# A change to a kernel

A Trainium2 kernel in raw Bass. Each change is traced through the code before it is run; then its result is given, and at the end why.

## The inputs

From the reference program:

~~~python
D_MODEL = 2048
BATCH = 1
SEQ = 256
DEPTH = 1
N_META = 16
D_ATTN = D_MODEL // 2
N_HEADS_SB = 16
HEAD_DIM_SB = D_ATTN // N_HEADS_SB
D_POOL = D_MODEL // 4
POOL_WINDOWS = (2, 4, 8, 16)
N_POOL_GROUPS = len(POOL_WINDOWS)
POOL_GROUP_DIM = D_POOL // N_POOL_GROUPS
D_CONV = D_MODEL // 4
CONV_WIDTH = 31
D_MIX = D_ATTN + D_POOL + D_CONV
D_IN_PROJ = 3 * D_ATTN + D_POOL + 2 * D_CONV
D_FF = ((8 * D_MODEL + 3 * 256 - 1) // (3 * 256)) * 256
BLOCK_Q = 128
EPS = 1e-6
kernel_name = "hybrid_stickbreak_pool_conformer_trunk"
_drawn_inputs = setup_inputs
def setup_inputs(seed: int = 0) -> dict:
    key = jax.random.key(seed)
    ks = jax.random.split(key, 20)
    f32 = jnp.float32
    def nrm(k, shape, scale):
        return jax.random.normal(k, shape, f32) * scale
    def gain(k, shape):
        return 1.0 + 0.05 * jax.random.normal(k, shape, f32)
    return {
        "x": nrm(ks[0], (BATCH, SEQ, D_MODEL), 1.0),
        "meta_tokens": nrm(ks[1], (N_META, D_MODEL), 1.0),
        "pre_mix_g": gain(ks[2], (DEPTH, D_MODEL)),
        "w_in": nrm(ks[3], (DEPTH, D_MODEL, D_IN_PROJ), D_MODEL ** -0.5),
        "w_pool": nrm(ks[4], (DEPTH, N_POOL_GROUPS, POOL_GROUP_DIM, POOL_GROUP_DIM), POOL_GROUP_DIM ** -0.5),
        "pool_scale": gain(ks[5], (DEPTH, D_POOL)),
        "w_dw": nrm(ks[6], (DEPTH, CONV_WIDTH, D_CONV), CONV_WIDTH ** -0.5),
        "b_dw": nrm(ks[7], (DEPTH, D_CONV), 0.02),
        "conv_ln_g": gain(ks[8], (DEPTH, D_CONV)),
        "conv_ln_b": nrm(ks[9], (DEPTH, D_CONV), 0.02),
        "w_pw": nrm(ks[10], (DEPTH, D_CONV, D_CONV), D_CONV ** -0.5),
        "mix_out_g": gain(ks[11], (DEPTH, D_MIX)),
        "w_out": nrm(ks[12], (DEPTH, D_MIX, D_MODEL), D_MIX ** -0.5),
        "post_mix_g": gain(ks[13], (DEPTH, D_MODEL)),
        "pre_ffn_g": gain(ks[14], (DEPTH, D_MODEL)),
        "w_gate": nrm(ks[15], (DEPTH, D_MODEL, D_FF), D_MODEL ** -0.5),
        "w_up": nrm(ks[16], (DEPTH, D_MODEL, D_FF), D_MODEL ** -0.5),
        "w_down": nrm(ks[17], (DEPTH, D_FF, D_MODEL), D_FF ** -0.5),
        "post_ffn_g": gain(ks[18], (DEPTH, D_MODEL)),
    }
def setup_inputs(seed=0):
    import zlib
    import numpy as np
    out = dict(_drawn_inputs(seed))
    spreads = {}
    factors = {'pool_scale': 2.684, 'b_dw': 3.513, 'conv_ln_b': 7.02}
    for name, (base, spread) in spreads.items():
        noise = np.random.default_rng([zlib.crc32(name.encode()), seed]).standard_normal(out[name].shape)
        drawn = base * np.exp(spread * noise) if base else spread * noise
        out[name] = __import__('jax').numpy.asarray(drawn.astype(out[name].dtype))
    for name, factor in factors.items():
        out[name] = (out[name] * factor).astype(out[name].dtype)
    return out
~~~

## The kernel

This version passes the check below. Parts that the changes do not touch are left out, as marked.

~~~python
from contextlib import ExitStack
import concourse.bass as bass
from concourse import mybir
F32 = mybir.dt.float32
F32R = mybir.dt.float32r
ALU = mybir.AluOpType
ACT = mybir.ActivationFunctionType
AX = mybir.AxisListType
P = 128
EPS = 1e-6
NEG = -1e30
WSLOTS = 4
CK = 4
BLK = 256
DCOLS = 512
LAG = 3
WARM_LOAD, WARM_SUM, WARM_ROWS, WARM_FFN = 9, 5, 19, 23
def build_trunk(nc, x, meta, pre_mix_g, w_in, w_pool, pool_scale, w_dw, b_dw, conv_ln_g, conv_ln_b, w_pw,
                mix_out_g, w_out, post_mix_g, pre_ffn_g, w_gate, w_up, w_down, post_ffn_g, out):
    _, SEQ, D = x.shape
    META = meta.shape[0]
    TOK = META + SEQ
    NQ = SEQ // P
    KT = D // P
    TAPS, DC = w_dw.shape[1], w_dw.shape[2]
    NPG, PG = w_pool.shape[1], w_pool.shape[2]
    DP = NPG * PG
    DA = D - DP - DC
    DH = 64
# ... lines 30 to 34 left out
    GROUPS = DA // BLK
    HPG = BLK // DH
    assert NQ == 2 and P < TOK - P and TOK <= KPAD and PG == P
# ... lines 38 to 41 left out
    Q_OUT = Q_ATT + GROUPS * PER_G
    FIRST = 5
    NOB = D // BLK
# ... lines 45 to 47 left out
    DN = D // DCOLS
# ... lines 49 to 51 left out
    def pair_at(n):
        g, h = n // HPG, n % HPG
        if g == GROUPS - 1:
            return Q_OUT + 1 + 4 * (h // 2)
        return SC + PER_G * g + 1 + 4 * (h // 2)
    NH = GROUPS * HPG
# ... lines 58 to 60 left out
    VT_AT = {SC + PER_G * g - 1: g for g in range(GROUPS)}
# ... lines 62 to 72 left out
    HALF, QUART = D // 2, D // 4
    MSEG = P // META
    XBANKS = 6
# ... lines 76 to 84 left out
    SIDE_G = DN_OUT = D // DCOLS
    OUT_G = 2 * DN_OUT
# ... lines 87 to 89 left out
    OUT_PIECES = [[slice(0, D // 2), slice(D // 2, D)],
                  [slice(0, D // 2), slice(D // 2, 3 * D // 4), slice(3 * D // 4, 7 * D // 8), slice(7 * D // 8, D)]]
    LAST = 4
    WIDE = 2 * DCOLS
    DW = D // WIDE
    NFG = FF // DCOLS
    NG = NFG + DW
# ... lines 97 to 101 left out
    BEGIN = [Q_FFN + KT * g for g in range(NFG)] + [Q_DOWN + FT * n for n in range(DW)]
# ... lines 103 to 121 left out
        f, d = min(max(q - Q_FFN, -WSLOTS), NFG * KT - WSLOTS), max(q - Q_DOWN, -WSLOTS)
        if q < Q_FFN:
            return 16 * (q // WSLOTS + 1)
        return 16 * (Q_FFN // WSLOTS) + 32 * (f // WSLOTS + 1) + 16 * (d // WSLOTS + 1)
    with ExitStack() as ctx:
        top = [(nc.sbuf_base + 63) // 64 * 64]
        def place(nbytes):
            at = top[0]
            top[0] += nbytes
            return at
        def sb_at(name, shape, dt, at):
            return nc.alloc_sbuf_tensor_at(name, shape, dt, offset=at)
        CE = CK * BLK
        raw = sb_at("raw", [P, WSLOTS, CE], F32, place(4 * WSLOTS * CE))
        w_hi = sb_at("w_hi", [P, WSLOTS, CE], F32R, place(4 * WSLOTS * CE))
        w_lo = sb_at("w_lo", [P, WSLOTS, CE], F32R, place(4 * WSLOTS * CE))
        a_in = place(4 * KT * 2 * TOK)
        u = sb_at("u", [P, KT, 2, TOK], F32R, a_in)
        uf = sb_at("uf", [P, KT, 2, SEQ], F32R, a_in)
        gmix = sb_at("gmix", [P, D], F32, a_in + 4 * (KT * 2 * TOK - D))
        gbc = sb_at("gbc", [P, D], F32, a_in)
        a_acc, a_sums = a_in + 4 * D, a_in + 4 * D + 4 * NQ * WIDE
        f_acc = [sb_at("f_acc0", [P, NQ, WIDE], F32, a_acc), sb_at("f_acc1", [P, NQ, WIDE], F32, a_sums)]
        IN_U = (a_in + 8 * KT * TOK - a_sums) // (24 * P)
        sums_u = sb_at("sums_u", [P, IN_U, 3, 2, P], F32R, a_sums)
        rows_d = f_acc[0][:, 0, 0:2 * SEQ].rearrange("p (k t) -> p k t", k=2)
        sums_d = f_acc[0][:, 0, 2 * SEQ:2 * SEQ + 4 * P].rearrange("p (s t) -> p s t", s=4)
        a_xt = place(4 * KT * SEQ)
        ysb = sb_at("ysb", [P, NQ, D], F32, a_xt)
        tx = sb_at("tx", [P, 4, DCOLS], F32, a_xt)
        t_lo = sb_at("t_lo", [P, 4, DCOLS], F32R, a_xt)
        t_hi = sb_at("t_hi", [P, 4, DCOLS], F32R, a_xt + 16 * DCOLS)
# ... lines 154 to 159 stand in the diff
        gated = sb_at("gated", [P, NQ, DCOLS], F32, a_y + 4 * KT * SEQ - 8 * DCOLS)
        sums_y = sb_at("sums_y", [P, max(len(SEVEN_U) - IN_U, 1), 3, 2, P], F32R, a_y)
        assert 32 * P * len(SEVEN_F) + 8 * DCOLS <= 4 * KT * SEQ and 24 * P * (len(SEVEN_U) - IN_U) <= 4 * KT * SEQ
        side = sb_at("side", [P, KT * SEQ], F32, a_y)
        a_c = place(4 * 1152)
        cst = sb_at("cst", [P, 1152], F32, a_c)
        cst_r = sb_at("cst_r", [P, 1152], F32R, a_c)
        a_ff = place(4 * FT * 2 * SEQ)
        ffn = sb_at("ffn", [P, FT, 2, SEQ], F32R, a_ff)
        AR = (FT - KT) * 2 * SEQ
        arena = sb_at("arena", [P, AR], F32, a_ff + 4 * KT * 2 * SEQ)
        arena_r = sb_at("arena_r", [P, AR], F32R, a_ff + 4 * KT * 2 * SEQ)
        assert top[0] <= nc.sbuf_usable_end
        def carve(tensor, at, *dims):
            n = 1
            for d in dims:
                n *= d
            ap = tensor[:, at:at + n]
            if len(dims) == 2:
                ap = ap.rearrange("p (a b) -> p a b", a=dims[0])
            if len(dims) == 3:
                ap = ap.rearrange("p (a b c) -> p a b c", a=dims[0], b=dims[1])
            return ap, at + n
        ident, c = carve(cst, 0, P)
        ones, c = carve(cst, c, P)
        NV = 3 * KT + PT + 3 * CT
        NB = NV - KT
        vec, c = carve(cst, c, NV)
        dw, c = carve(cst, c, TAPS * CT)
        eps, c = carve(cst, c, 1)
        ss0, c = carve(cst, c, 3)
        ssx, c = carve(cst, c, NQ, 2)
        ident_r, _ = carve(cst_r, c, P)
        blk, c = carve(cst, c, P)
        r0, c = carve(cst, c, 3)
        ssd, c = carve(cst, c, NQ, DN)
        sst, c = carve(cst, c, NQ)
        rd, c = carve(cst, c, NQ)
        ra, c = carve(cst, c, NQ)
        ssy, c = carve(cst, c, NQ, DN)
        ssr, c = carve(cst, c, NQ)
        r1, c = carve(cst, c, NQ)
        ssh, c = carve(cst, c, NQ)
        r2c, c = carve(cst, c, NQ)
        assert c <= 1152
        V_PRE, V_MIX, V_FFN = 0, KT, 2 * KT
        V_PS, V_BDW = 3 * KT, 3 * KT + PT
        V_LNG, V_LNB = V_BDW + CT, V_BDW + 2 * CT
        wpw, c = carve(side, 0, CT, DC)
        wpl, c = carve(side, c, NPG, PG)
        sq4, c = carve(side, c, CT, SEQ)
        xmt = sq4[:, 0, :].rearrange("p (k t) -> p k t", k=KT)
        xmg = sq4[:, 1, :].rearrange("p (k t) -> p k t", k=KT)
        acc_o, c = carve(side, c, SEQ)
        sq_o, c = carve(side, c, SEQ)
        assert c <= KT * SEQ
        GP = TAPS - 1
        SM = TOK - META + (TOK - P) + (TOK - 2 * P)
        S0, S1, S2 = 0, TOK - META, TOK - META + TOK - P
        glu, c = carve(arena, 0, CT, GP + TOK)
        xsm = arena[:, c:c + D // MSEG]
        cy, c = carve(arena, c, CT, SEQ)
        mf, c = carve(arena, c, CT, SEQ)
        mask, c = carve(arena, c, SM)
        negtri_r, _ = carve(arena_r, c, P)
        negtri, c = carve(arena, c, P)
# ... lines 226 to 244 stand in the diff
        sp_hi, _ = carve(arena_r, c, 2, SM)
        zm, c = carve(arena, c, 2, SM)
        lg, c = carve(arena, c, 2, SM)
        sp_lo, _ = carve(arena_r, c, 2, SM)
        sp, c = carve(arena, c, 2, SM)
        wt, c = carve(arena, c, 4, SM)
        wt = wt.rearrange("p (a b) c -> p a b c", a=2)
        assert c <= AR
        xr, e = carve(arena, over, 3, D)
        assert e <= c
        pu, e = carve(arena, over, PT, TOK)
        pw0, e = carve(arena, e, PT, TOK)
        pw1, e = carve(arena, e, PT, TOK)
        pooled, e = carve(arena, e, PT, SEQ)
        assert e <= c
        yg, e = carve(arena, over, NQ, D)
# ... lines 261 to 266 stand in the diff
        raw_landed = [sem(f"raw_landed{s}") for s in range(WSLOTS)]
        hi_done, lo_done, chunks_used = sem("hi_done"), sem("lo_done"), sem("chunks_used")
        x_landed = [sem(f"x_landed{m}") for m in range(3)]
        grow_landed, vec_landed, sw_landed, gbc_landed, stored = (
            sem("grow_landed"), sem("vec_landed"), sem("sw_landed"), sem("gbc_landed"), sem("stored"))
        const_step, const_ready, pads_ready, pads0, lg_done = (
            sem("const_step"), sem("const_ready"), sem("pads_ready"), sem("pads0"), sem("lg_done"))
        signs_rounded, sp_hi_done, sp_lo_done = sem("signs_rounded"), sem("sp_hi_done"), sem("sp_lo_done")
        ss_dve, ss_act, r0_done, xs_dve, xs_act = (
            sem("ss_dve"), sem("ss_act"), sem("r0_done"), sem("xs_dve"), sem("xs_act"))
        blk_step, ssm_made, meta_turned, meta_kept, meta_done = (
            sem(n) for n in ("blk_step", "ssm_made", "meta_turned", "meta_kept", "meta_done"))
        grow_turned, grow_done, vec_turned, vec_done, u_made, u_hi, u_lo = (
            sem("grow_turned"), sem("grow_done"), sem("vec_turned"), sem("vec_done"), sem("u_made"), sem("u_hi"),
            sem("u_lo"))
        a_kept, gate_sig, glu_done, tap_done = sem("a_kept"), sem("gate_sig"), sem("glu_done"), sem("tap_done")
        pu_kept, pool_step, mix_made, pm_done, ssp_made, rp_done, pn_done, pool_hi, pool_lo = (
            sem("pu_kept"), sem("pool_step"), sem("mix_made"), sem("pm_done"), sem("ssp_made"), sem("rp_done"),
            sem("pn_done"), sem("pool_hi"), sem("pool_lo"))
        lnm_made, ln_cent, ln_sq, lnv_made, ln_r, ln_y, ln_act, pw_made, oc_done, ssc_made, rc_done, cn_done, \
            conv_hi, conv_lo = (sem(n) for n in ("lnm_made", "ln_cent", "ln_sq", "lnv_made", "ln_r", "ln_y", "ln_act",
                                                 "pw_made", "oc_done", "ssc_made", "rc_done", "cn_done",
                                                 "conv_hi", "conv_lo"))
        v_kept, q_kept, k_kept, vt_made, vt_kept = (
            sem("v_kept"), sem("q_kept"), sem("k_kept"), sem("vt_made"), sem("vt_kept"))
        z_made, zm_done, log_step, sp_done, sum_made, lw_done, wt_done, o_made, o_sq, o_hi, o_acc, o_lo = (
            sem(n) for n in ("z_made", "zm_done", "log_step", "sp_done", "sum_made", "lw_done", "wt_done", "o_made",
                             "o_sq", "o_hi", "o_acc", "o_lo"))
        ssa_made, ra_done, part_kept, out_half, y_done, y_sq, yg_done, ssr_done, r1_done = (
            sem(n) for n in ("ssa_made", "ra_done", "part_kept", "out_half", "y_done", "y_sq", "yg_done", "ssr_done",
                             "r1_done"))
        x_again, gmix_landed, tiles_added = sem("x_again"), sem("gmix_landed"), sem("tiles_added")
        rows_done, turned, h2_hi, h2_lo, h2_sq, r2c_done = (
# ... lines 300 to 333 left out
        def _(sp_eng):
            sp_eng.dma_start(xr[:, 2, 0:D // MSEG], meta.rearrange("t (s c) -> (t s) c", s=MSEG)).then_inc(x_landed[2], 16)
# ... lines 336 to 352 left out
            with sp_eng.Fori(0, GROUPS) as g:
# ... lines 354 to 387 left out
        def _(pool):
# ... lines 389 to 398 left out
            pool.affine_select(blk3, blk3, [[-MSEG, META], [0, MSEG]], ALU.is_ge, 0.0, base=0,
                               channel_multiplier=1).then_inc(blk_step, 1)
            pool.wait_ge(blk_step, 2)
            pool.affine_select(blk3, blk3, [[MSEG, META], [0, MSEG]], ALU.is_ge, 0.0, base=MSEG - 1,
                               channel_multiplier=-1).then_inc(blk_step, 1)
            pool.affine_select(ident, ident, [[-1, P]], ALU.not_equal, 1.0, base=0,
                               channel_multiplier=1).then_inc(const_ready, 1)
            pool.affine_select(negtri, negtri, [[-1, P]], ALU.is_ge, 0.0, base=0,
                               channel_multiplier=1).then_inc(const_ready, 1)
            for at, n, base in ((S0, P - META, META), (S1, P, 0), (S2, TOK - 2 * P, 0)):
                pool.affine_select(mask[:, at:at + n], mask[:, at:at + n], [[1, n]], ALU.is_gt, NEG, base=base,
                                   channel_multiplier=-1).then_inc(const_ready, 1)
            at = 0
            for v in (mix_out_g, pre_ffn_g, pool_scale, b_dw, conv_ln_g, conv_ln_b):
                n = v.shape[1] // P
                pool.dma_start(vrow[at:at + n, :], v.rearrange("a (c p) -> (a c) p", p=P)).then_inc(vec_landed, 16)
                at += n
            pool.dma_start(drow[0:TAPS * CT, :], w_dw.rearrange("a w (c p) -> (a w c) p", p=P)).then_inc(vec_landed, 16)
            pool.wait_ge(meta_kept, 1)
            pool.wait_ge(grow_done, 1)
            gains = vec[:, V_PRE:V_PRE + KT].rearrange("p (k a) -> p k a", a=1).to_broadcast([P, KT, META])
            pool.tensor_tensor(xmg, xmt, gains, ALU.mult).then_inc(meta_done, 1)
            pool.wait_ge(meta_done, 1)
            pool.tensor_copy(u[:, :, 0, 0:META], xmg).then_inc(meta_done, 1)
            pool.wait_ge(meta_done, 2)
            pool.tensor_tensor(u[:, :, 1, 0:META], xmg, u[:, :, 0, 0:META].bitcast(F32), ALU.subtract).then_inc(meta_done, 1)
            pool.wait_ge(x_landed[1], 16)
            pool.dma_start(wpl, w_pool.rearrange("a g c d -> c (a g) d")).then_inc(sw_landed, 16)
            pool.dma_start(wpw, w_pw.rearrange("a (c p) n -> p (a c) n", p=P)).then_inc(sw_landed, 16)
            pool.memset(glu[:, :, 0:GP], 0.0).then_inc(pads_ready, 1)
            pool.wait_ge(const_ready, 2)
            pool.tensor_copy(negtri_r, negtri).then_inc(signs_rounded, 1)
            pool.tensor_copy(negones_r, negones).then_inc(signs_rounded, 1)
# ... lines 432 to 437 stand in the diff
            pool.tensor_tensor(sq4[:, 0, :], sq4[:, 0, :], sq4[:, 1, :], ALU.add).then_inc(tiles_added, 1)
# ... lines 439 to 444 stand in the diff
                pool.tensor_tensor(sq4[:, 0, :], sq4[:, 0, :], sq4[:, 1, :], ALU.add).then_inc(tiles_added, 1)
            pool.wait_ge(ssp_made, 1)
            pool.wait_ge(tap_done, TAPS * CT)
            add_tiles(cy, 2)
            pool.wait_ge(ln_sq, 1)
            add_tiles(sq4, 3)
            pool.wait_ge(oc_done, 2)
            add_tiles(sq4, 4)
            pool.wait_ge(ssm_made, 1)
            pool.tensor_copy(ident_r, ident).then_inc(ident_rounded, 1)
        def hi_view(ap):
            return ap.bitcast(F32)
        def x_turned(kt, lo=0, hi=SEQ):
            at = kt // XBANKS % 2 * SEQ
            return ps[:, 2 + kt % XBANKS, at + lo:at + hi]
        @block.scalar
        def _(act):
            def split_hi(q, slot, turn):
                act.wait_ge(raw_landed[slot], landed(q))
                if not isinstance(q, int) or q >= WSLOTS:
                    act.wait_ge(chunks_used, q - WSLOTS + 1)
                act.activation(w_hi[:, slot, :], raw[:, slot, :], ACT.Copy).then_inc(hi_done, 1)
            def split(q):
                split_hi(q, q % WSLOTS, q // WSLOTS)
            step = [0]
            def inv_rms(dst, src, n, done):
                act.activation(dst, src, ACT.Ln, bias=eps[0:dst.shape[0]], scale=1.0 / n).then_inc(log_step, 1)
                step[0] += 1
                act.wait_ge(log_step, step[0])
                act.activation(dst, dst, ACT.Exp, scale=-0.5).then_inc(done, 1)
            act.dma_start(grow[0:KT, :], pre_mix_g.rearrange("a (c p) -> (a c) p", p=P)).then_inc(grow_landed, 16)
            act.preload_act_table_set("natural_log_exp_and_others")
            act.wait_ge(const_step, 6)
            act.wait_ge(x_landed[2], 16)
            act.activation(xsm, xr[:, 2, 0:D // MSEG], ACT.Square, accum_out=ss0[:, 2:3]).then_inc(ss_act, 1)
            act.wait_ge(ssm_made, 1)
            inv_rms(r0[:, 2:3], ps[:, 3, 0:1], D, r0_done)
            act.wait_ge(r0_done, 1)
            act.activation(xsm, xr[:, 2, 0:D // MSEG], ACT.Copy, scale=r0[:, 2:3]).then_inc(xs_act, 1)
# ... lines 484 to 488 left out
            for m in range(NQ):
                act.wait_ge(x_landed[m], 16)
                act.activation(xs[:, m, HALF:D], xr[:, m, HALF:D], ACT.Square, accum_out=ssx[:, m, 1:2]).then_inc(ss_act, 1)
                act.wait_ge(ss_dve, 2 * m + 2)
                inv_rms(r0[:, m:m + 1], ss0[:, m:m + 1], D, r0_done)
            def scaled(m, n):
                cols = slice(n * QUART, (n + 1) * QUART)
                act.activation(xs[:, m, cols], xr[:, m, cols], ACT.Copy, scale=r0[:, m:m + 1]).then_inc(xs_act, 1)
            def input_tiles(kts):
                for kt in kts:
                    act.wait_ge(u_made, kt + 1)
                    act.activation(u[:, kt, 0, META:TOK], x_turned(kt), ACT.Copy,
# ... lines 501 to 534 left out
            def y_squares(n, m):
# ... lines 536 to 538 left out
                act.activation(h2rows[:, NQ - 1, D - DCOLS:D], ysb[:, m, n * DCOLS:(n + 1) * DCOLS], ACT.Square,
                               accum_out=ssy[:, m, n:n + 1]).then_inc(y_sq, 1)
            for q in range(WSLOTS, Q_FFN):
# ... lines 542 to 545 left out
                if q == X_AGAIN:
                    act.wait_ge(o_lo, PAIRS)
                    for m in range(NQ):
                        act.dma_start(xrow[:, m, :], x[0, m * P:(m + 1) * P, :]).then_inc(x_again, 16)
                    act.dma_start(gmix[:, :], post_mix_g.to_broadcast([P, D])).then_inc(gmix_landed, 16)
                if q == VEC_AT + LAG:
                    act.wait_ge(vec_turned, 1)
                    act.copy(vec[:, KT:NV], ps[:, 7, 0:NB]).then_inc(vec_done, 1)
                    act.copy(dw, ps[:, 7, P:P + TAPS * CT]).then_inc(vec_done, 1)
                for i in range(2):
                    if e == Q_CONV + 2 * i * CK + CK - 1:
                        act.wait_ge(chunks_used, e + 1)
                        if i:
                            act.wait_ge(glu_done, 1)
                        act.copy(a_s, ps[:, 0:2, 0:TOK]).then_inc(a_kept, 1)
                    if e == Q_CONV + 2 * i * CK + 2 * CK - 1:
                        act.wait_ge(chunks_used, e + 1)
                        act.activation(sg, ps[:, 2:4, 0:TOK], ACT.Sigmoid).then_inc(gate_sig, 1)
                        act.preload_act_table_set("natural_log_exp_and_others")
                    if e == Q_POOL + (i + 1) * CK - 1:
                        act.wait_ge(chunks_used, e + 1)
                        b = pool_bank[i]
                        act.copy(pu[:, 2 * i:2 * i + 2, :], ps[:, b:b + 2, 0:TOK]).then_inc(pu_kept, 1)
                if Q_ATT <= e < Q_OUT:
                    g, b = (e - Q_ATT) // PER_G, (e - Q_ATT) % PER_G
                    if b % CK == CK - 1:
                        act.wait_ge(chunks_used, e + 1)
                        if b < CK:
                            if g == 1:
                                act.wait_ge(pads_ready, 3)
                            if g >= 2:
                                act.wait_ge(vt_made, g - 1)
                            act.copy(vb[g % 2][:, :, 0:TOK], ps[:, 2:4, 0:TOK]).then_inc(v_kept, 1)
# ... lines 579 to 586 stand in the diff
                            act.copy(kb[g % 2][:, :, 0:TOK], ps[:, 0:2, 0:TOK]).then_inc(k_kept, 1)
                if q - LAG in VT_AT:
                    g = VT_AT[q - LAG]
                    act.wait_ge(vt_made, g + 1)
                    if g >= 2:
                        act.wait_ge(o_made, HPG // 2 * (g - 1))
                    for m in range(2):
                        act.copy(vT[g % 2][:, :, m * P:(m + 1) * P],
                                 ps[:, 5 + m, 0:KPAD].rearrange("p (k d) -> p k d", k=3)).then_inc(vt_kept, 1)
                if q - VALUES - LAG in PAIR_AT:
                    head_pair_out(PAIR_AT[q - VALUES - LAG])
                if q - NEAR in PAIR_AT:
                    soft(PAIR_AT[q - NEAR])
                if q == PE_MIX + LAG:
                    act.wait_ge(mix_made, 1)
                    for g in range(NPG):
                        act.activation(mf[:, g, :], ps[:, 5 + g // 2, (g % 2) * SEQ:(g % 2 + 1) * SEQ], ACT.Copy,
                                       scale=vec[:, V_PS + g:V_PS + g + 1]).then_inc(pm_done, 1)
                    act.wait_ge(pm_done, NPG)
                    act.activation(sq4, mf, ACT.Square).then_inc(pm_done, 1)
                if q == PE_SSP + LAG:
                    act.wait_ge(ssp_made, 1)
                    inv_rms(rside, ps[:, 7, 0:SEQ], DP, rp_done)
                if q == PE_SSP + LAG + 1:
                    act.wait_ge(pn_done, PT)
                    act.copy(ffn[:, DA // P:DA // P + PT, 0, :], mf).then_inc(pool_hi, 1)
                if q == PE_LNM + LAG + 1:
                    act.wait_ge(ln_cent, CT)
                    act.activation(sq4, cy, ACT.Square).then_inc(ln_sq, 1)
                if q == PE_LNV + LAG:
                    act.wait_ge(lnv_made, 1)
                    act.wait_ge(pn_done, PT)
# ... lines 619 to 648 left out
            def mixed_rms(m):
                act.wait_ge(ssr_done, m + 1)
                inv_rms(r1[:, m:m + 1], ssr[:, m:m + 1], D, r1_done)
# ... lines 652 to 729 left out
            for q in range(Q_FFN + 10, END + 4):
                if q < END:
# ... lines 732 to 741 left out
                    if g == 0 and ch == 11:
                        act.wait_ge(h2_sq, NQ)
                        inv_rms(r2c, ssh, D, r2c_done)
# ... lines 745 to 752 left out
                    if g == NFG and ch == 4:
                        act.preload_act_table_set("natural_log_exp_and_others")
                        act.wait_ge(chunks_used, Q_DOWN)
                        act.dma_start(gbc[:, :], post_ffn_g.to_broadcast([P, D])).then_inc(gbc_landed, 16)
# ... lines 757 to 765 left out
            for k, (m, j) in enumerate(QUARTERS):
# ... lines 767 to 771 left out
                if j == 1:
                    act.wait_ge(sst_done, m + 1)
                    inv_rms(rd[:, m:m + 1], sst[:, m:m + 1], D, rd_done)
        @block.vector
        def _(dve):
# ... lines 777 to 791 left out
            def input_tiles(kts):
                for kt in kts:
                    dve.wait_ge(u_hi, kt + 1)
                    dve.scalar_tensor_tensor(u[:, kt, 1, META:TOK], x_turned(kt), vec[:, V_PRE + kt:V_PRE + kt + 1],
                                             hi_view(u[:, kt, 0, META:TOK]), ALU.mult, ALU.subtract).then_inc(u_lo, 1)
# ... lines 797 to 800 left out
            scaled(0, HALF, D)
# ... lines 802 to 842 left out
            def attn_part(n, m):
                cols = slice(n * DCOLS, (n + 1) * DCOLS)
# ... lines 845 to 848 left out
            def gained(n, m):
                cols = slice(n * DCOLS, (n + 1) * DCOLS)
# ... lines 851 to 855 left out
            def rows(m, n):
                cols = slice(n * DCOLS, (n + 1) * DCOLS)
# ... lines 858 to 861 left out
            def first_input_lo(m, *kts):
                for kt in kts:
                    dve.wait_ge(h2_hi, CK * m + kt // 2 * 2 + 2)
                    cols = slice(m * P, (m + 1) * P)
# ... lines 866 to 873 left out
            for q in range(WSLOTS, Q_FFN):
# ... lines 875 to 881 left out
                for i in range(2):
                    if q - 4 == Q_CONV + 2 * i * CK + 2 * CK - 1:
                        dve.wait_ge(a_kept, i + 1)
                        dve.wait_ge(gate_sig, i + 1)
                        dve.tensor_tensor(glu[:, 2 * i:2 * i + 2, GP:GP + TOK], a_s, sg, ALU.mult).then_inc(glu_done, 1)
                for n in TAPS_AT.get(q, ()):
                    w, t = TAP_ORDER[n]
                    if n == 0:
                        dve.wait_ge(vec_done, 2)
                        dve.wait_ge(pads_ready, 1)
# ... lines 892 to 894 left out
                    src = glu[:, t, META + w:META + w + SEQ]
# ... lines 896 to 906 left out
                if q == POOL_AT:
                    dve.wait_ge(pu_kept, 2)
                    src = pu
                    for n in range(NPG):
# ... lines 911 to 913 left out
                        dve.tensor_tensor(dst[:, n:NPG, lo:TOK], src[:, n:NPG, lo:TOK], src[:, n:NPG, lo - d:TOK - d],
                                          ALU.add).then_inc(pool_step, 1)
                        dve.wait_ge(pool_step, 2 * n + 1)
                        dve.scalar_tensor_tensor(pooled[:, n, :], dst[:, n, META:TOK], 1.0 / (2 * d), pu[:, n, META:TOK],
# ... lines 918 to 925 left out
                if q == PE_SSP + LAG + 1:
                    dve.wait_ge(pool_hi, 1)
                    at = DA // P
                    dve.tensor_tensor(ffn[:, at:at + PT, 1, :], mf, hi_view(ffn[:, at:at + PT, 0, :]),
# ... lines 930 to 946 left out
                if q == PE_SSC + LAG + 1:
                    dve.wait_ge(conv_hi, 1)
                    at = (DA + DP) // P
                    dve.tensor_tensor(ffn[:, at:KT, 1, :], mf, hi_view(ffn[:, at:KT, 0, :]),
# ... lines 951 to 1020 left out
            def weight_sums(q, z):
                at = [(q - 1) % WSLOTS, q % WSLOTS]
                b11, b12, b21, b22 = (raw[:, at[k], j * DCOLS:(j + 1) * DCOLS] for k in range(2) for j in range(2))
                for k in range(2):
                    dve.wait_ge(raw_landed[at[k]], landed(q - 1 + k))
# ... lines 1026 to 1101 left out
            def scaled_quarter(g, m, j, k):
# ... lines 1103 to 1106 left out
                cols = slice(j * DCOLS, (j + 1) * DCOLS)
# ... lines 1108 to 1174 left out
        def _(pe):
            def products(q, slot, kts, rhs, outs, first, last, one_bank):
                pe.wait_ge(lo_done, q + 1)
                for k, kt in enumerate(kts):
                    x_hi, x_lo = rhs(kt)
                    for m in range(2):
                        at = slice(k * BLK + m * P, k * BLK + (m + 1) * P)
                        start = first and k == 0
                        pe.matmul(outs[m], w_hi[:, slot, at], x_hi, start=start and not (one_bank and m), stop=False,
                                  skip_group_check=True)
                        pe.matmul(outs[m], w_hi[:, slot, at], x_lo, start=False, stop=False, skip_group_check=True)
                        mm = pe.matmul(outs[m], w_lo[:, slot, at], x_hi, start=False,
                                       stop=last and k == len(kts) - 1, skip_group_check=True)
                mm.then_inc(chunks_used, 1)
            def pairs(q, slot, kts, fresh, bank, first, last):
                pe.wait_ge(lo_done, q + 1)
                for k, kt in enumerate(kts):
                    if fresh:
                        pe.wait_ge(h2_lo, kt + 1)
                    for m in range(2):
                        at = slice(k * BLK + m * P, k * BLK + (m + 1) * P)
                        pe.matmul(ps[:, bank + m, :].rearrange("p (a t) -> p a t", a=2), w_hi[:, slot, at],
                                  u[:, kt, :, 0:SEQ], start=first and k == 0, stop=False, skip_group_check=True)
                        mm = pe.matmul(ps[:, bank + m, 0:SEQ], w_lo[:, slot, at], u[:, kt, 0, 0:SEQ], start=False,
                                       stop=last and k == len(kts) - 1, skip_group_check=True)
                mm.then_inc(chunks_used, 1)
            def normed(kt, lo=0):
                return u[:, kt, 0, lo:TOK], u[:, kt, 1, lo:TOK]
# ... lines 1203 to 1206 left out
            def wide(bank):
                return [ps[:, bank, 0:TOK], ps[:, bank + 1, 0:TOK]]
            def column_sums(dst, srcs, made):
                for n, s in enumerate(srcs):
                    mm = pe.matmul(dst, ones, s, start=n == 0, stop=n == len(srcs) - 1)
                mm.then_inc(made, 1)
# ... lines 1213 to 1226 left out
            for h in range(2):
                mm = pe.transpose(ps[:, 0, SEQ + h * P:SEQ + (h + 1) * P], xsm[:, h * P:(h + 1) * P], ident)
            mm.then_inc(meta_turned, 1)
            keep_warm(WARM_ROWS)
            def turn_rows(m, kts):
                for kt in kts:
# ... lines 1233 to 1247 left out
                    mm = pe.transpose(x_turned(kt, m * P, (m + 1) * P), xs[:, m, kt * P:(kt + 1) * P], ident)
                    if m == 1:
                        mm.then_inc(u_made, 1)
# ... lines 1251 to 1266 left out
            def first_proj(outs):
                for kt in range(KT):
                    q, k = kt // CK, kt % CK
                    if k == 0:
                        pe.wait_ge(lo_done, q + 1)
                    pe.wait_ge(u_lo, kt + 1)
                    x_hi, x_lo = normed(kt)
                    for m in range(2):
                        at = slice(k * BLK + m * P, k * BLK + (m + 1) * P)
                        pe.matmul(outs[m], w_hi[:, q, at], x_hi, start=kt == 0, stop=False, skip_group_check=True)
                        pe.matmul(outs[m], w_hi[:, q, at], x_lo, start=False, stop=False, skip_group_check=True)
                        mm = pe.matmul(outs[m], w_lo[:, q, at], x_hi, start=False, stop=kt == KT - 1,
                                       skip_group_check=True)
                    if k == CK - 1:
                        mm.then_inc(chunks_used, 1)
                        for m, kts in LATER.get(q, ()):
                            turn_rows(m, kts)
            def proj(q0, outs, one_bank=False, lo=0):
                for s in range(CK):
                    early_work(q0 + s)
                    pe.wait_ge(u_lo, (s + 1) * CK)
                    products(q0 + s, s, range(s * CK, (s + 1) * CK), lambda kt: normed(kt, lo), outs,
                             s == 0, s == CK - 1, one_bank)
            for i in range(2):
                if i:
                    pe.wait_ge(a_kept, i)
                    proj(i * 2 * CK + Q_CONV, wide(0))
                else:
                    first_proj(wide(0))
                if i:
                    pe.wait_ge(gate_sig, i)
                proj(i * 2 * CK + (Q_CONV + CK), wide(2))
            pe.wait_ge(a_kept, 2)
            proj(Q_POOL, wide(0))
            proj(Q_POOL + CK, wide(pool_bank[1]))
            tiles_of = ((S0, META), (S1, P), (S2, 2 * P))
# ... lines 1303 to 1319 stand in the diff
                n2 = SM - S2
                step = S2 - SEQ
                pe.wait_ge(sp_lo_done, pr + 1)
                if pr == 0:
                    pe.wait_ge(signs_rounded, 2)
                for part in (sp_hi, sp_lo):
                    for e in range(2):
                        pe.matmul(ps[:, 5 + e, 0:SM], negtri_r, part[:, e], start=False, stop=False, skip_group_check=True)
                for part in (sp_hi, sp_lo):
                    for e in range(2):
                        z = ps[:, 5 + e, :]
                        ends = z[:, SEQ - step:SEQ + step].rearrange("p (a t) -> p a t", a=2)[:, :, step - n2:step]
                        pe.matmul(z[:, P - META:SEQ], negones_r, part[:, e, S1:S2], start=False, stop=False,
                                  skip_group_check=True)
                        mm = pe.matmul(ends, negones_r,
                                       part[:, e, S2:SM].rearrange("p (a t) -> p a t", a=1).to_broadcast([P, 2, n2]),
                                       start=False, stop=part is sp_lo, skip_group_check=True)
                mm.then_inc(sum_made, 1)
            def values(kt):
                g, t = 2 * kt // HPG, 2 * kt % HPG // 2
                pe.wait_ge(wt_done, kt + 1)
                if kt:
                    pe.wait_ge(o_lo, kt)
                for k, (at, t0) in enumerate(tiles_of):
                    for e in range(2):
                        mm = pe.matmul(ps[e * DH:(e + 1) * DH, 7, t * SEQ + t0 - META:(t + 1) * SEQ],
                                       vT[g % 2][:, k, t * P + e * DH:t * P + (e + 1) * DH],
                                       wt[:, kt % 2, e, at:at + TOK - t0], start=k == 0, stop=k == 2,
                                       skip_group_check=True)
                mm.then_inc(o_made, 1)
            def side_work(q):
                if q - VALUES in PAIR_AT:
# ... lines 1352 to 1356 left out
                if q in VT_AT:
                    g = VT_AT[q]
                    pe.wait_ge(v_kept, g + 1)
                    if g == 0:
                        pe.wait_ge(pm_done, NPG + 1)
                        pe.wait_ge(pads0, 2)
                    else:
                        pe.wait_ge(lw_done, HPG // 2 * g)
                    for m in range(2):
                        for k in range(3):
                            mm = pe.transpose(ps[:, 5 + m, k * P:(k + 1) * P], vb[g % 2][:, m, k * P:(k + 1) * P], ident)
                    mm.then_inc(vt_made, 1)
                if q == PE_MIX:
                    pe.wait_ge(sw_landed, 32)
                    pe.wait_ge(pu_kept, 2)
                    pe.wait_ge(pool_step, 2 * NPG)
                    for g in range(NPG):
                        mm = pe.matmul(ps[:, 5 + g // 2, (g % 2) * SEQ:(g % 2 + 1) * SEQ], wpl[:, g, :],
                                       pooled[:, g, :], start=True, stop=True)
                    mm.then_inc(mix_made, 1)
                if q == PE_SSP:
                    pe.wait_ge(tiles_added, 2)
                    pe.wait_ge(vec_done, 2)
                    column_sums(ps[:, 7, 0:SEQ], [sq4[:, 0, :]], ssp_made)
                if q == PE_LNM:
                    pe.wait_ge(tiles_added, 4)
                    pe.wait_ge(k_kept, (q - SC) // PER_G + 1)
                    column_sums(ps[:, 0, 0:SEQ], [sq4[:, 0, :]], lnm_made)
                if q == PE_LNV:
                    pe.wait_ge(tiles_added, 6)
                    column_sums(ps[:, 0, 0:SEQ], [sq4[:, 0, :]], lnv_made)
                if q in (PE_PW, PE_PW + 1):
                    b = q - PE_PW
                    pe.wait_ge(ln_act, CT)
                    pe.wait_ge(k_kept, (PE_PW - SC) // PER_G + 1)
                    for m in range(2):
                        d0 = (2 * b + m) * P
                        for t in range(CT):
                            mm = pe.matmul(ps[:, b, m * SEQ:(m + 1) * SEQ], wpw[:, t, d0:d0 + P], mf[:, t, :],
                                           start=t == 0, stop=t == CT - 1)
                    mm.then_inc(pw_made, 1)
                if q == PE_SSC:
                    pe.wait_ge(tiles_added, 8)
                    pe.wait_ge(v_kept, GROUPS)
                    column_sums(ps[:, 2, 0:SEQ], [sq4[:, 0, :]], ssc_made)
# ... lines 1402 to 1408 stand in the diff
            for g in range(GROUPS):
                for b, outs in enumerate((wide(2), two(4), wide(0))):
                    q0 = Q_ATT + g * PER_G + b * CK
                    if b == 0:
                        pe.wait_ge(gate_sig, 2)
                        if g:
# ... lines 1415 to 1421 stand in the diff
                            pe.wait_ge(k_kept, g)
                    if b == 2 and q0 > PE_PW:
                        pe.wait_ge(oc_done, 2)
                    if b == 2 and PE_LNV < q0 < PE_PW:
                        pe.wait_ge(ln_r, 1)
                    for s in range(CK):
                        side_work(q0 + s)
                        lo = META if b == 1 else 0
                        products(q0 + s, s, range(s * CK, (s + 1) * CK), lambda kt: normed(kt, lo), outs,
                                 s == 0, s == CK - 1, b == 1)
            def out_products(g, s, halves):
                q = Q_OUT + g * OC + s
                slot = q % WSLOTS
                pe.wait_ge(lo_done, q + 1)
                if g < SIDE_G:
                    pe.wait_ge(pool_lo, 1)
                    if 2 * s >= PT:
                        pe.wait_ge(conv_lo, 1)
                else:
                    pe.wait_ge(o_lo, 2 * s + 2)
                for k in range(2):
                    kt = KT0[g < SIDE_G] + 2 * s + k
                    mv = slice(k * DCOLS, (k + 1) * DCOLS)
                    for m in halves:
                        o = ps[:, 2 * ((g + 1) % 2) + m, :]
                        rows_m = slice(m * P, (m + 1) * P)
                        first, last = s == 0 and k == 0, s == OC - 1 and k == 1
                        pe.matmul(o, ffn[:, kt, 0, rows_m], w_hi[:, slot, mv], start=first, stop=False)
                        pe.matmul(o, ffn[:, kt, 0, rows_m], w_lo[:, slot, mv], start=False, stop=False)
                        mm = pe.matmul(o, ffn[:, kt, 1, rows_m], w_hi[:, slot, mv], start=False, stop=last)
                return mm
            for g in range(OUT_G):
                if g == 0:
                    pe.wait_ge(v_kept, GROUPS)
                if g == 1:
                    pe.wait_ge(k_kept, GROUPS)
# ... lines 1458 to 1473 left out
            for s in range(OC):
                mm = out_products(OUT_G - 1, s, [0])
            mm.then_inc(out_half, 1)
# ... lines 1477 to 1490 left out
            def right(q, j):
                at = slice(j * DCOLS, (j + 1) * DCOLS)
                return [w_hi[:, q % WSLOTS, at], w_lo[:, q % WSLOTS, at]]
            def plain_products(q, quarters):
# ... lines 1495 to 1499 left out
                for m, j in quarters:
                    if g == 0:
                        pe.wait_ge(h2_lo, CK * m + kt + 1 if kt < CK else CK + kt + 1)
                    mm = three(quarter(g, m, j), left(g, kt, m), right(q, j), ch == 0, ch == chs - 1)
                return mm
# ... lines 1505 to 1532 left out
            def turn_inner(b):
                pe.wait_ge(p_done, NQ * (b + 1))
                for m in range(NQ):
                    for t in range(4):
                        at = t % 2 * SEQ + m * P
                        mm = pe.transpose(ps[:, 4 * (b % 2) + 2 + t // 2, at:at + P], gated[:, m, t * P:(t + 1) * P], ident)
                mm.then_inc(f_turned, 1)
# ... lines 1540 to 1574 left out
            for m, j, c0, c1 in late:
                for ch in range(c0, c1):
# ... lines 1577 to 1581 left out
                    mm = plain_products(BEGIN[NG - 1] + ch, [(m, j)])
                if c1 == FT:
                    mm.then_inc(half_made, 1)
# ... lines 1585 to 1600 left out
~~~

## The check

Each version is built for the chip and then run in the instruction-level simulator with its race detector on. The run must end, and the outputs must be finite and agree with the reference within bounds. A version can fail by a data race, a semaphore race, a deadlock, NaN or inf, wrong values, a read of memory that it has not written, or a refusal by the build. The simulator fills memory that was never written with NaN and refuses most reads of bytes that still belong to an earlier tile.

## Change 1, to the kernel above

~~~diff
--- before.py
+++ after.py
@@ -154,6 +154,7 @@
         rows_u = tx[:, 0, :].rearrange("p (k t) -> p k t", k=2)
         sums_w = tx[:, 1, :].rearrange("p (s t) -> p s t", s=4)
         xs = sb_at("xs", [P, NQ, D], F32, a_xt)
+        qb = [sb_at(f"qb{g}", [P, 4, SEQ], F32, a_xt + 4 * D * g + 2 * D) for g in range(2)]
         a_y = place(4 * KT * SEQ)
         h2rows = sb_at("h2rows", [P, NQ, D], F32, a_y)
         sums_f = sb_at("sums_f", [P, len(SEVEN_F), 4, 2, P], F32R, a_y)
@@ -226,19 +227,17 @@
         negones_r, _ = carve(arena_r, c, P)
         negones, c = carve(arena, c, P)
         rside, c = carve(arena, c, SEQ)
-        qb, kb, vb, vT = [None] * 2, [None] * 2, [None] * 2, [None] * 2
+        kb, vb, vT = [None] * 2, [None] * 2, [None] * 2
         grow, e = carve(arena, c, P)
         vrow, e = carve(arena, e, P)
         drow, e = carve(arena, e, P)
         a_s, e = carve(arena, e, 2, TOK)
         sg, e = carve(arena, e, 2, TOK)
         assert e - c <= 2 * SEQ + 4 * KPAD + 3 * BLK
-        qb[0], c = carve(arena, c, 2, SEQ)
         kb[0], c = carve(arena, c, 2, KPAD)
         vb[0], c = carve(arena, c, 2, KPAD)
         vT[0], c = carve(arena, c, 3, BLK)
         over = c
-        qb[1], c = carve(arena, c, 2, SEQ)
         kb[1], c = carve(arena, c, 2, KPAD)
         vb[1], c = carve(arena, c, 2, KPAD)
         vT[1], c = carve(arena, c, 3, BLK)
@@ -261,6 +260,10 @@
         assert e <= AR
         xrow, e = carve(arena, 0, NQ, D)
         ps = ctx.enter_context(nc.psum_tensor("ps", [P, 8, 512], F32))
+        def heads_q(g, e):
+            return qb[g % 2].rearrange("p (m e) t -> p m e t", e=2)[e * DH:e * DH + DH, :, e, :]
+        def others_q(g, e):
+            return qb[g % 2].rearrange("p (m e) t -> p m e t", e=2)[DH - e * DH:P - e * DH, :, e, :]
         def sem(name):
             return ctx.enter_context(nc.semaphore(name))
         slot_free = sem("slot_free")
@@ -432,6 +435,11 @@
             pool.wait_ge(glu_done, 2)
             pool.memset(kb[0][:, :, TOK:KPAD], 0.0).then_inc(pads0, 1)
             pool.memset(vb[0][:, :, TOK:KPAD], 0.0).then_inc(pads0, 1)
+            pool.wait_ge(vec_done, 2)
+            for e in range(2):
+                pool.wait_ge(pads0, 2 + e)
+                pool.memset(others_q(0, e), 0.0).then_inc(pads0, 1)
+            pool.wait_ge(pads0, 4)
             pool.wait_ge(pm_done, NPG + 1)
             pool.tensor_tensor(sq4[:, 0:2, :], sq4[:, 0:2, :], sq4[:, 2:4, :], ALU.add).then_inc(tiles_added, 1)
             pool.wait_ge(tiles_added, 1)
@@ -439,6 +447,10 @@
             pool.wait_ge(pn_done, PT)
             pool.memset(kb[1][:, :, TOK:KPAD], 0.0).then_inc(pads_ready, 1)
             pool.memset(vb[1][:, :, TOK:KPAD], 0.0).then_inc(pads_ready, 1)
+            for e in range(2):
+                pool.wait_ge(pads_ready, 3 + e)
+                pool.memset(others_q(1, e), 0.0).then_inc(pads_ready, 1)
+            pool.wait_ge(pads_ready, 5)
             def add_tiles(src, n):
                 pool.tensor_tensor(sq4[:, 0:2, :], src[:, 0:2, :], src[:, 2:4, :], ALU.add).then_inc(tiles_added, 1)
                 pool.wait_ge(tiles_added, 2 * n - 1)
@@ -579,8 +591,9 @@
                         elif b < 2 * CK:
                             if g >= 2:
                                 act.wait_ge(z_made, HPG // 2 * (g - 1))
-                            act.mul(qb[g % 2], ps[:, 4, :].rearrange("p (m t) -> p m t", m=2),
-                                    DH ** -0.5).then_inc(q_kept, 1)
+                            for e in range(2):
+                                act.mul(heads_q(g, e), ps[e * DH:e * DH + DH, 4, :].rearrange("p (m t) -> p m t", m=2),
+                                        DH ** -0.5).then_inc(q_kept, 1)
                         else:
                             if g >= 2:
                                 act.wait_ge(z_made, HPG // 2 * (g - 1))
@@ -1303,17 +1316,18 @@
             def scores(pr):
                 g, t = 2 * pr // HPG, 2 * pr % HPG // 2
                 pe.wait_ge(k_kept, g + 1)
-                pe.wait_ge(q_kept, g + 1)
+                pe.wait_ge(q_kept, 2 * (g + 1))
                 if g == 0:
-                    pe.wait_ge(pads0, 2)
+                    pe.wait_ge(pads0, 4)
+                if g == 1:
+                    pe.wait_ge(pads_ready, 5)
                 if pr:
                     pe.wait_ge(lw_done, pr)
                 pe.wait_ge(vt_kept, 2 * (g + 1))
                 for k, (at, t0) in enumerate(tiles_of):
                     for e in range(2):
-                        half = slice(e * DH, e * DH + DH)
-                        mm = pe.matmul(ps[:, 5 + e, at:at + TOK - t0], kb[g % 2][half, t, k * P:(k + 1) * P],
-                                       qb[g % 2][half, t, t0 - META:SEQ], start=k == 0, stop=k == 2,
+                        mm = pe.matmul(ps[:, 5 + e, at:at + TOK - t0], kb[g % 2][:, t, k * P:(k + 1) * P],
+                                       qb[g % 2][:, 2 * t + e, t0 - META:SEQ], start=k == 0, stop=k == 2,
                                        skip_group_check=True)
                 mm.then_inc(z_made, 1)
             def later_sums(pr):
@@ -1402,7 +1416,7 @@
                 if q == PE_SSA:
                     pe.wait_ge(o_acc, DA // P)
                     pe.wait_ge(o_lo, DA // P)
-                    pe.wait_ge(q_kept, GROUPS)
+                    pe.wait_ge(q_kept, 2 * GROUPS)
                     for m in range(NQ):
                         mm = pe.matmul(ps[:, 4, m:m + 1], acc_o[:, m * P:(m + 1) * P], ones[:, 0:1], start=True, stop=True)
                     mm.then_inc(ssa_made, 1)
@@ -1415,7 +1429,7 @@
                             pe.wait_ge(v_kept, g)
                     if b == 1:
                         if g:
-                            pe.wait_ge(q_kept, g)
+                            pe.wait_ge(q_kept, 2 * g)
                     if b == 2:
                         pe.wait_ge(pu_kept, 1)
                         if g:
~~~

### Trace

1. Hunks in order.
- `qb` becomes two standalone F32 tensors `[P, 4, SEQ]` at `a_xt + 4*D*g + 2*D`.
- The arena loses `qb[0]` and `qb[1]`, so `kb`, `vb`, `vT`, `over` and the later carvings move.
- `heads_q` and `others_q` are new views.
- Pool gains a `vec_done` wait and two memsets counted on `pads0` (now up to 4), then two on `pads_ready` (now up to 5).
- ACT's one `mul` from PSUM bank 4 becomes two half-partition ones; `q_kept` counts 2 per group.
- `scores` uses all 128 partitions and waits for `q_kept`, `pads0` 4 and `pads_ready` 5.
- The waits at `PE_SSA` and `b == 1` are doubled.

2. Bytes of the new `qb`. With D = 2048 and SEQ = 256, each is 4·256·4 = 4096 bytes. `qb[0]` takes a_xt+4096..8192 and `qb[1]` a_xt+12288..16384. The area is 4·16·256 = 16384 bytes, so both fit. `xs[:, m, 1024:2048]` and `ysb[:, m, 1024:2048]` share these bytes. `rows_u` and `sums_w` lie in a_xt+0..4096, outside.

3. Can the Pool memset hit `xs` before its last transpose? `first_proj` waits `u_lo, kt + 1` through kt = 15, so every `x_turned` transpose is over before its last products. Pool first waits `glu_done, 2`; DVE got there through `gate_sig, 2`, which ACT raises after a later `chunks_used`. PE matmuls complete in program order per the Trainium skill's "TensorE: Matmul & The Clock Gate". The memsets are therefore behind the `xs` readers, and so is ACT's first `heads_q` write.

4. Can `ysb` be written while `qb` is still read? The last group g = 3 uses `qb[1]`; its pairs are placed at `Q_OUT + 1` and `Q_OUT + 5`. Side groups take four chunks each (eight k-tiles, two per chunk). If the parts land in `ysb` column by column, n = 0 and 1 cover columns 0..1023, bytes 0..4096 of each row, outside `qb`. Part n = 2 ends with chunk `Q_OUT + 11`, after the scores at `Q_OUT + 5` on the same in-order PE. The writers of `ysb` are left out, but the 2*D offset is clear under this schedule.

5. Views and zero coverage. `heads_q(g, 0)` is partitions 0..63, slots 0 and 2; `heads_q(g, 1)` is partitions 64..127, slots 1 and 3. `others_q(g, 0)` is partitions 64..127, slots 0 and 2; `others_q(g, 1)` is partitions 0..63, slots 1 and 3. The four parts tile the buffer with no overlap. PE reads slot `2 * t + e`, matching m = t. Each ACT `mul` reads `[64, 2, 256]` from PSUM and writes the same partitions. For e = 0 the contraction gives q·k over 0..63 plus zeros times finite keys of the other head, so the old score remains. Key columns 272..383 are zeroed by the pad memsets, so no NaN enters the product there.

6. Semaphore counts. `pads0`: kb gives 1, vb gives 2, then the waits at 2 and 3 precede the new increments to 3 and 4. The older `pads0, 2` wait before the transposes can only be met by the first two. `pads_ready`: glu 1, kb[1] and vb[1] 3, then waits at 3 and 4, ending at 5. ACT's `pads_ready, 3` still means the same two memsets. `q_kept`: g = 0 gives 2, g = 1 gives 4, g = 3 gives 8; scores wait 2, 4, .., 8, `b == 1` waits 2g and `PE_SSA` waits 8. Every target is reached exactly, and all increments are ACT's.

7. Could the new Pool wait on `vec_done` hang? ACT raises it after `vec_turned`, which depends on DMAs Pool issued earlier; none of Pool's later work stands before it in the printed lines. PE's `pads0, 4` needs only that wait and two memsets. `pads_ready, 5` follows `pn_done`, needed already for 3. No cycle appears.

8. Arena around c. `grow` is c+0..128, `vrow` 128..256, `drow` 256..384, `a_s` 384..928, `sg` 928..1472. Previously `kb[0]` began at c+512; now it is c+0..768, `vb[0]` 768..1536, `vT[0]` 1536..2304. Pool's kb pad is `TOK:KPAD` = 272..384 and 656..768. The first run now lies in `drow`, whereas it used to lie in `a_s`. Does `glu_done, 2` order it after the transpose of `drow`? The new `vec_done, 2` wait comes after this memset, so it does not protect it. `glu_done` 2 follows chunk `Q_CONV + 15` on PE. If `VEC_AT` is at or below that chunk, the transpose precedes it in PE order. `VEC_AT` and `early_work` are left out. The first tap waits `vec_done, 2`, and ACT copies the vectors only `LAG` steps after; taps can begin after the first glu near q = 11, which suggests an early `VEC_AT`. No printed line makes it later than 15. The exposure stays possible, not shown.

9. The other moves there. ACT's `vb[0]` copy now covers `a_s` as well as `sg`; the old one at c+1280 already covered `sg` up to 1472, read by the same glu instruction, so one ordering serves both. `kb[0]` over `grow` and `vrow` is written by ACT after its own `vec_done` copies. The `e - c` assert compares 1472 with 2816, and the real room is now 2304.

10. After `over`: kb1 0..768, vb1 768..1536, vT1 1536..2304, zm 2304, lg 3136, sp 3968, wt 4800..6464. `xr` needs 6144, which fits. `pu`..`pooled` ends at 4288, also within. The kb1 pads now both lie in `pu`, guarded by `pn_done, PT`. `zm`, `lg` and `sp` overlay `pw1` and `pooled`; scores come after PE's `pm_done, NPG + 1` at the first `VT_AT`, hence after the mix read `pooled`. `yg` ends at 4096 and newly touches the start of `sp`, whose work ends before the attention outputs that y needs.

11. Legality: memsets on SBUF by Pool start at partitions 0 or 64, and ACT reads PSUM. The scores contract 128 partitions in F32 into banks 5 and 6 as before. Nothing there is refused by a known rule.

12. Weighing: values, counts and sizes close. The riskiest access is the kb[0] pad memset over `drow`, held by `glu_done, 2` if the vector transpose stands before the second gate chunk, as the tap schedule indicates. A data race there is the main alternative; a pass is the forecast.

Verdict before the run: it passes the check (chance of passing: 77 in 100).

### Result

The version passed the check.

## Why change 1 passed

A near version failed with a data race:

~~~text
RaceCondition: Serialization hazard (Pool instruction with Q7 core 4 writing SBUF partitions 64-79 then Pool instruction with Q7 core 0 writing SBUF partitions 64-79): the earlier instruction is Pool instruction #36 and engine Pool is only synchronized with Pool instructions through #32 when the current instruction issues; two Q7 cores both reading, or both writing, the same 16 SBUF partitions at the same time can corrupt data and hang the Pool engine (seen on trn2 hardware). Make the Pool engine wait for the earlier instruction's completion before it issues the current one.
Earlier instruction:
[cut]
~~~

From that version to this one:

~~~diff
--- before.py
+++ after.py
@@ -438,5 +438,7 @@
             pool.wait_ge(vec_done, 2)
             for e in range(2):
+                pool.wait_ge(pads0, 2 + e)
                 pool.memset(others_q(0, e), 0.0).then_inc(pads0, 1)
+            pool.wait_ge(pads0, 4)
             pool.wait_ge(pm_done, NPG + 1)
             pool.tensor_tensor(sq4[:, 0:2, :], sq4[:, 0:2, :], sq4[:, 2:4, :], ALU.add).then_inc(tiles_added, 1)
@@ -447,5 +449,7 @@
             pool.memset(vb[1][:, :, TOK:KPAD], 0.0).then_inc(pads_ready, 1)
             for e in range(2):
+                pool.wait_ge(pads_ready, 3 + e)
                 pool.memset(others_q(1, e), 0.0).then_inc(pads_ready, 1)
+            pool.wait_ge(pads_ready, 5)
             def add_tiles(src, n):
                 pool.tensor_tensor(sq4[:, 0:2, :], src[:, 0:2, :], src[:, 2:4, :], ALU.add).then_inc(tiles_added, 1)
~~~

The weak point is a Pool memset on half the partitions between full-width Pool instructions. `others_q(0, 0)` starts at partition 64, so its Q7 core 0 writes 64-79. The pad memset of `vb[0]` before it starts at partition 0, so its core 4 writes 64-79.

The near version lacked `pool.wait_ge(pads0, 2 + e)`. Its message names that pattern, core 4 then core 0 on 64-79. The earlier instruction is #36, while Pool was synchronized only through #32. The pair is likely the `vb[0]` pad memset and `others_q(0, 0)`; the printed part names no buffers.

The rule comes from the message: two cores must not both read, or both write, the same 16 partitions at once. The buffers need not overlap. The Trainium skill's GPSIMD Engine Reference adds that consecutive Pool instructions are no barrier between cores.

Here `pads0` is 2 only after both pad memsets complete, so the e = 0 wait holds the shifted memset back. The e = 1 wait, at 3, holds the return to start 0 in `others_q(0, 1)` until `others_q(0, 0)` is complete; `pool.wait_ge(pads0, 4)` then holds the `sq4` add behind `others_q(0, 1)`, whose cores 0-3 serve 0-63 just as in the add. `pads_ready` repeats this: glu, `kb[1]` and `vb[1]` make 3, the `others_q(1, e)` memsets make 4 and 5, and `pool.wait_ge(pads_ready, 5)` precedes the later adds. A version lacking only that second set is not run.

The trace in hindsight. The forecast was right, but the main hazard was never examined. Step 6 counted the deciding waits correctly, as semaphore arithmetic; step 11 noted starts "at partitions 0 or 64" without asking which Q7 core then owns 64-79.

Step 12 is false in "The riskiest access is the kb[0] pad memset over `drow`": the near run broke on Pool writes to 64-79 by core 4 and then core 0, with the `kb[0]` placement unchanged between the two versions.

Steps 4, 8 and 9 rested on left-out lines: the `ysb` writers, where scores are issued, and `VEC_AT`. The pass shows no race reported there in this simulated run; it settles nothing about the chip.

To carry over. When a change adds Pool compute instructions on a partition range that starts elsewhere than their neighbours' ranges, recount the Q7 cores from each start partition, and check for a Pool wait on the earlier instruction's completion both going into the shifted range and coming back.
